# A change to a kernel

A Trainium2 kernel in raw Bass. Each change is traced through the code before it is run; then its result is given, and at the end why.

## The inputs

From the reference program:

~~~python
D_MODEL = 1024
BATCH = 1
SEQ = 256
DEPTH = 2
N_MEM = 256
HEAD_DIM = 64
SWA_HEADS = 8
SWA_KV_HEADS = 2
SWA_GROUP = SWA_HEADS // SWA_KV_HEADS
WINDOW = 128
SB_HEADS = 8
SB_BLOCK = 128
HGRN_HEAD_DIM = 128
HGRN_HEADS = D_MODEL // HGRN_HEAD_DIM
HGRN_CHUNK = 32
XA_HEADS = 4
XA_HEAD_DIM = D_MODEL // XA_HEADS
D_FF = 128 * ((8 * D_MODEL // 3 + 127) // 128)
CONV_WIDTH = 3
ROPE_THETA = 10000.0
EPS = 1e-6
N_EVEN = (DEPTH + 1) // 2
N_ODD = DEPTH // 2
SWA_Q_W = SWA_HEADS * HEAD_DIM
SWA_KV_W = SWA_KV_HEADS * HEAD_DIM
SB_W = SB_HEADS * HEAD_DIM
AB_IN = SWA_Q_W + 2 * SWA_KV_W + 3 * SB_W
AB_OUT = SWA_Q_W + SB_W
N_MIXERS = 2
POOL_WINDOWS = (2, 4, 8, 16)
POOL_GROUPS = len(POOL_WINDOWS)
POOL_GROUP_DIM = D_MODEL // POOL_GROUPS
N_HEADS = 16
N_KV_GROUPS = 4
HEADS_PER_GROUP = N_HEADS // N_KV_GROUPS
HEAD_DIM_2 = D_MODEL // N_HEADS
Q_DIM = N_HEADS * HEAD_DIM_2
KV_DIM = N_KV_GROUPS * HEAD_DIM_2
N_BRANCHES = 3
CMP_STRIDE = 16
CMP_BLOCK = 2 * CMP_STRIDE
def setup_inputs(seed=0):
    out = dict(first_inputs(seed))
    for name, value in second_inputs(seed + 1).items():
        if name != "x":
            out[name + "_2"] = value
    return out
def setup_inputs(seed=0):
    import zlib
    import numpy as np
    out = dict(_drawn_inputs(seed))
    spreads = {}
    factors = {'norm_cross': 8.0,
     'norm_mem': 5.31,
     'swa_q_norm': 5.954,
     'swa_k_norm': 7.579,
     'hgrn_o_norm': 3.441,
     'xa_q_norm': 8.0,
     'xa_k_norm': 7.681,
     'nsa_pe_k_2': 23.017,
     'nsa_pe_v_2': 3.737,
     'swa_sinks': 8.0}
    for name, (base, spread) in spreads.items():
        noise = np.random.default_rng([zlib.crc32(name.encode()), seed]).standard_normal(out[name].shape)
        drawn = base * np.exp(spread * noise) if base else spread * noise
        out[name] = __import__('jax').numpy.asarray(drawn.astype(out[name].dtype))
    for name, factor in factors.items():
        out[name] = (out[name] * factor).astype(out[name].dtype)
    return out
~~~

## The kernel

This version passes the check below. Parts that the changes do not touch are left out, as marked.

~~~python
from contextlib import ExitStack
import concourse.bass as bass
import numpy as np
from concourse import mybir
F32 = mybir.dt.float32
F32R = mybir.dt.float32r
I32 = mybir.dt.int32
U32 = mybir.dt.uint32
ALU = mybir.AluOpType
ACT = mybir.ActivationFunctionType
AX = mybir.AxisListType.X
P = 128
T = 256
D = 1024
NB = D // P
BLK = T
SLOT = 16 * P
QUARTERS = 4
BANKS = 3
RAWS = 6
DEPTH = 4
# ... lines 22 to 24 left out
HALF = MOE_FF // 2
ALPHA = 4.0 ** 0.25
NCMP = 15
MASKED = -1.0e30
HG_LEVELS = 7
ROUND = 1.5 * 2.0 ** 23
_C1 = 6.28125
_C2 = round((2.0 * np.pi - _C1) * 2.0 ** 20) / 2.0 ** 20
TWO_PI = (_C1, _C2, 2.0 * np.pi - _C1 - _C2)
PI = 3.1415925
# ... lines 35 to 41 left out
    for layer in range(2):
# ... lines 43 to 49 left out
    for part in range(2):
# ... lines 51 to 63 left out
FIRST = SLOTS - 8 * PER_EXPERT
AHEAD = 3
STREAM = SLOTS + DEPTH
CONST = {}
# ... lines 68 to 75 left out
PARAM = {}
# ... lines 77 to 81 left out
    PARAM[_name] = (_at, _n)
    _at += _n
N_PARAM = _at
def build(nc, stream, x_in, mem_in, pos_in, params, consts, stage_consts, w1_in, out):
    ctx = ExitStack()
    with ctx:
# ... lines 88 to 90 left out
        def sb(name, cols, dt=F32):
            at = used[0]
# ... lines 93 to 96 left out
        def over(name, first, cols, dt=F32, skip=0):
            return nc.alloc_sbuf_tensor_at(name, [P, cols], dt, offset=placed[first] + skip * 4)
        def sem(name):
            return ctx.enter_context(nc.semaphore(name))
        raw = [sb(f"raw{i}", SLOT) for i in range(RAWS)]
# ... lines 102 to 104 left out
        hh = sb("hh", NB * BLK, F32R)
        hl = sb("hl", NB * BLK, F32R)
        ahi = sb("ahi", HALF * BLK, F32R)
        alo = sb("alo", HALF * BLK, F32R)
        hf = sb("hf", NB * BLK)
        rstd = sb("rstd", BLK)
        const = sb("const", N_CONST)
        par = sb("par", N_PARAM)
        stage = sb("stage", 1024)
        zero = sb("zero", P, F32R)
        small = sb("small", 640)
# ... lines 116 to 119 left out
        hg_values = over("hg_values", "ahi", 2048)
# ... lines 121 to 124 left out
        ident_r = over("ident_r", "const", P, F32R)
        rope_tmp = over("rope_tmp", "alo", 4 * BLK)
        sb_z = over("sb_z", "alo", 3072)
        ps = ctx.enter_context(nc.psum_tensor("ps", [P, 8, 512], F32))
        assert used[0] <= nc.sbuf_base, (used[0], nc.sbuf_base)
        def C(name, a=0, n=None):
            at, size = CONST[name]
            return const[:, at + a:at + (size if n is None else a + n)]
        def R(name, a=0, n=1):
            return par[:, PARAM[name][0] + a:PARAM[name][0] + a + n]
        def W(block, n=1):
            return work[:, block * BLK:(block + n) * BLK]
        def Wc(col, n):
            return work[:, col:col + n]
        def xb(b, n=1):
            return x[:, b * BLK:(b + n) * BLK]
        def banks(b, n=2):
            return ps[:, b:b + n, :].rearrange("p b c -> p (b c)")
        def r3(ap, b):
            return ap.rearrange("p (b c) -> p b c", b=b)
        raw_loaded = [sem(f"raw_loaded{i}") for i in range(RAWS)]
        hi_ready = sem("hi_ready")
        lo_ready = [sem(f"lo_ready{i}") for i in range(RAWS)]
        slot_used = sem("slot_used")
        banks_drained = sem("banks_drained")
# ... lines 150 to 152 left out
        acc_drained = sem("acc_drained")
        dve_step = sem("dve_step")
        act_step = sem("act_step")
# ... lines 156 to 161 stand in the diff
        w1_loaded = sem("w1_loaded")
# ... lines 163 to 168 stand in the diff
        rstd_ready = sem("rstd_ready")
        mean_ready = sem("mean_ready")
        norm_scaled = sem("norm_scaled")
        hi_done = sem("hi_done")
        ln_centred = sem("ln_centred")
        x_ready = sem("x_ready")
        h_ready = sem("h_ready")
# ... lines 176 to 209 left out
        d_ready = sem("d_ready")
# ... lines 211 to 216 stand in the diff
        hg_turned = sem("hg_turned")
        hg_kept = sem("hg_kept")
# ... lines 219 to 309 left out
        CMP_LANE = 66
        CMP_COLS = (20 * BLK, 24 * BLK)
# ... lines 312 to 316 left out
        HG_OUT = [W((2 * s + 8) if s < 4 else (2 * s - 8 if s < 8 else 2 * s), 2) for s in range(16)]
        SCORE_BANK = (0, 6)
        ident = ident_r[:, :].bitcast(F32)
# ... lines 320 to 327 left out
            return 2 + 2 * (u % 2)
# ... lines 329 to 334 stand in the diff
        def xa_bank(pair):
# ... lines 336 to 369 left out
        def wait_lo(eng, g, e=0):
            eng.wait_ge(lo_ready[g % RAWS], e * (PER_EXPERT // RAWS) + (g // RAWS + 1))
        def few_flag(eng):
            eng.wait_ge(few_ready, 1)
# ... lines 374 to 384 stand in the diff
                sp.dma_start(raw[g % RAWS][:, :], stream[source]).then_inc(raw_loaded[g % RAWS], 16)
            def expert_slot(g):
                part, s = divmod(g - FIRST, HALF + HALF // 2)
                return (g - s % 2, s % 2) if s < HALF else (g, None)
            for g in range(RAWS, FIRST):
                load(g, source_of(g))
            with sp.Fori(0, EXPERTS) as e:
                for g in range(FIRST, FIRST + PER_EXPERT):
                    sp.wait_ge(slot_used, e * PER_EXPERT + (g + 1 - RAWS))
                    at, half = expert_slot(g)
                    to = raw[g % RAWS]
                    if half is None:
                        sp.dma_start(to[:, :], stream[e * PER_EXPERT + at]).then_inc(raw_loaded[g % RAWS], 16)
# ... lines 398 to 408 left out
        def _(pool):
            def split_lo(g, e=0, odd=0):
                pool.wait_ge(hi_ready, e * PER_EXPERT + (g + 1))
                nc.gpsimd.tensor_tensor(wlo[g % RAWS][:, :], raw[g % RAWS][:, :], whi[hi_at(g, odd)][:, :].bitcast(F32),
                                        ALU.subtract).then_inc(lo_ready[g % RAWS], 1)
# ... lines 414 to 426 left out
        def _(act):
            chain = [0]
            def link(ins):
                chain[0] += 1
                ins.then_inc(act_step, 1)
                act.wait_ge(act_step, chain[0])
            def split_hi(g, e=0, odd=0):
                act.wait_ge(raw_loaded[g % RAWS], e * (16 * PER_EXPERT // RAWS) + 16 * (g // RAWS + 1))
                if g >= DEPTH:
                    act.wait_ge(slot_used, e * PER_EXPERT + (g - DEPTH + 1))
                nc.scalar.activation(whi[hi_at(g, odd)][:, :], raw[g % RAWS][:, :], ACT.Copy).then_inc(hi_ready, 1)
            def split_phase(name, then=None):
                ph = PHASES[name]
                for s in range(ph.n):
                    split_hi(ph.g + s + DEPTH)
                    if then is not None and s in then:
                        then[s]()
            def load_log_exp():
                act.preload_act_table_set("natural_log_exp_and_others")
            def norm_act(n, count, eps):
                act.wait_ge(sums_ready, n + 1)
                link(nc.scalar.activation(rstd[:, :], ps[:, 7, 0:BLK], ACT.Ln, scale=1.0 / count, bias=eps_ap(eps)))
                nc.scalar.activation(rstd[:, :], rstd[:, :], ACT.Exp, scale=-0.5).then_inc(rstd_ready, 1)
            def round_quarter(c, src):
                nc.scalar.activation(hh[:, c * 512:(c + 1) * 512], src[:, c * 512:(c + 1) * 512], ACT.Copy).then_inc(hi_done, 1)
# ... lines 452 to 459 stand in the diff
                    act.wait_ge(ln_centred, QUARTERS * i + c + 1)
                    nc.scalar.activation(hf[:, c * 512:(c + 1) * 512], x[:, c * 512:(c + 1) * 512], ACT.Square).then_inc(squares_ready, 1)
# ... lines 462 to 468 stand in the diff
                    if c and not last:
                        act.wait_ge(x_ready, QUARTERS * i + c)
                        round_quarter(c - 1, x)
            def eps_ap(eps):
                return C("eps6") if eps == 1e-6 else C("eps5")
# ... lines 474 to 485 left out
            def softmax_act(kind, u0, between=None):
# ... lines 487 to 491 left out
                for step in range(len(us) + 2):
                    if step < len(us):
                        exponentials(kind, u0 + step, P * key_tiles(kind, us[step][1]), SCORE_BANK[(u0 + step) % 2])
                    if step >= 2:
# ... lines 496 to 499 left out
                        nc.scalar.activation(r3(PT[u % 2], 4)[:, :, 0:nk], r3(banks(2), 4)[:, :, 0:nk], ACT.Copy).then_inc(pt_copied, 1)
                    if between is not None and step in between:
# ... lines 502 to 512 stand in the diff
                            gate = Wc(512 * ((ph.g + s) % BANKS), BLK)
                            act.wait_ge(banks_drained, ph.e + s + 1)
                            nc.scalar.activation(gate, gate, ACT.Silu).then_inc(gate_act, 1)
                        else:
                            silu_gate(ph, s)
                        split_hi(ph.g + s + DEPTH)
                    if i == 2:
                        load_log_exp()
            def silu_gate(ph, s):
# ... lines 522 to 524 left out
                nc.scalar.activation(Wc(512 * bank, BLK), ps[:, bank, 0:BLK], ACT.Silu).then_inc(gate_act, 1)
            def xa_act(layer, before):
# ... lines 527 to 549 left out
                for s in range(12):
# ... lines 551 to 566 left out
                    if s == 9:
# ... lines 568 to 570 left out
                        load_log_exp()
                    if s == 10:
                        keep_values(1)
                keep_values(2)
# ... lines 575 to 592 stand in the diff
                nc.scalar.activation(SB_T[u], SB_T[u], ACT.Exp, scale=-1.0).then_inc(sb_exp, 1)
            softmax_act("swa", SWA_U, {u - 1: lambda u=u: sb_small(u) for u in range(4)})
# ... lines 595 to 597 left out
            for u in range(4):
                act.wait_ge(d_ready, u + 1)
                at_least(act, sb_pv_done, u - 1)
# ... lines 601 to 612 stand in the diff
            def gates_of_f():
                act.wait_ge(banks_drained, hg.e + 4)
                nc.scalar.activation(W(32, 8), W(8, 8), ACT.Sigmoid, scale=-1.0)
                nc.scalar.activation(W(8, 8), W(8, 8), ACT.Sigmoid).then_inc(hg_sig, 1)
            def log_decays():
# ... lines 618 to 620 left out
                for h in range(8):
                    ins = nc.scalar.activation(HG_D[0][:, h * BLK:(h + 1) * BLK], W(8 + h), ACT.Ln,
                                               scale=small[:, 440 + h:441 + h], bias=small[:, 432 + h:433 + h])
# ... lines 624 to 626 left out
            def decay_factors(k):
# ... lines 628 to 631 left out
                    nc.scalar.activation(hg_tiles(d)[:, :, 1, :], hg_tiles(W(8, 8))[:, :, 1, :], ACT.Exp).then_inc(hg_e, 1)
# ... lines 633 to 643 stand in the diff
                    log_decays()
                if s == 9:
                    act.wait_ge(hg_s, 3)
                    nc.scalar.activation(HG_A[:, :, 1, :], r3(banks(4), 8), ACT.Copy).then_inc(hg_a, 1)
                if 6 <= s <= 13 and s != 8:
                    decay_factors(s - 4 if s < 8 else s - 5)
# ... lines 650 to 656 stand in the diff
            def out_squares(c):
                act.wait_ge(hg_o, c + 1)
                nc.scalar.activation(hf[:, c * 512:(c + 1) * 512], ps[:, c, :], ACT.Square).then_inc(hg_osq, 1)
            def out_log(c):
                act.wait_ge(hg_osum, c + 1)
                nc.scalar.activation(W(8 + 2 * c, 2), ps[:, 4 + c, :], ACT.Ln, scale=1.0 / 128, bias=C("eps6")).then_inc(hg_ln, 1)
            def out_rstd(c):
# ... lines 664 to 670 stand in the diff
            out_log(0)
# ... lines 672 to 785 left out
        def _(pe):
# ... lines 787 to 791 left out
            def keep_warm(bank, n):
                for _ in range(n):
                    mm(ps[:, bank, 0:BLK], zero[:, :], zero[:, :].unsqueeze(1).to_broadcast([P, 2, P]), start=True, stop=True)
# ... lines 795 to 814 left out
            def proj_pe(name, h, then=None, idle=0, norm=None):
                ph = PHASES[name]
                for s in range(ph.n):
                    proj_slot(ph, s, h=h, idle=0 if s else idle, norm=None if s else norm)
                    if then is not None and s in then:
                        then[s]()
# ... lines 821 to 856 left out
            def norm_pe(n):
                sums_pe(hf, 7, lambda c: pe.wait_ge(squares_ready, QUARTERS * n + c + 1)).then_inc(sums_ready, 1)
# ... lines 859 to 881 left out
            def softmax_pe(kind, u0, o0, q_at, k_at, v_at, cmp=None, between=None):
                us = units(kind)
                branches = 2 if kind == "nsa" else 1
                for step in range(len(us) + 3):
                    if step < len(us):
# ... lines 887 to 898 left out
                        for h in range(4):
                            at = place(kind, h)
# ... lines 901 to 917 left out
                    if step >= 3:
# ... lines 919 to 932 left out
                        for h in range(4):
                            at = 2 * place(kind, h)
# ... lines 935 to 939 left out
            def xa_pe(layer, h):
# ... lines 941 to 1009 left out
                products(0)
# ... lines 1011 to 1019 stand in the diff
                    last = mm(ps[:, 3 + b // 2, (b % 2) * 256:(b % 2 + 1) * 256], C("ones64"), W(18 + b), start=True, stop=True)
                last.then_inc(head_sums, 1)
            def swa_half_turns():
                pe.wait_ge(rope_in, 1)
                for b in range(5):
                    last = mm(ps[:, 3 + b // 2, (b % 2) * 256:(b % 2 + 1) * 256], C("rot"), W(b), start=True, stop=True)
                last.then_inc(rope_rot, 1)
            def swa_key_copies():
                pe.wait_ge(heads_ready, 1)
# ... lines 1029 to 1035 stand in the diff
                for b in range(4):
                    last = turn(ps[:, 5 + tt, b * P:(b + 1) * P], W(14 + b)[:, tt * P:(tt + 1) * P])
            last.then_inc(v_turned, 1)
# ... lines 1039 to 1044 stand in the diff
                    rows = slice(64 * h, 64 * h + 64)
                    for kt in range(2):
# ... lines 1047 to 1069 left out
            for u in range(4):
# ... lines 1071 to 1074 left out
                for h in range(2):
                    for kt in range(2):
                        last = mm(ps[64 * h:64 * h + 64, 4 + 2 * (o % 2), 0:256], Wc(9728 + kt * 512 + (2 * u + h) * 64, 64),
                                  PT[u % 2][:, h * 512 + kt * 256:h * 512 + (kt + 1) * 256], start=(kt == 0), stop=(kt == 1))
                last.then_inc(sb_pv_done, 1)
            proj_pe("ab_out", 2, {1: lambda: norm_pe(1)})
# ... lines 1081 to 1088 stand in the diff
                for tt in range(2):
# ... lines 1090 to 1092 left out
            def hg_scores(k):
                lv, d = HG_ROUNDS[k], HG_D[k % 3]
                pairs = [(0, 1)] if lv == 0 else [(0, 0), (1, 1)]
                if k == 0:
                    pe.wait_ge(hg_kf, 1)
                    pe.wait_ge(banks_drained, hg.e + 8)
# ... lines 1099 to 1108 left out
                last.then_inc(hg_s, 1)
            def after_hg_slot(s):
# ... lines 1111 to 1117 stand in the diff
            pe.wait_ge(hg_a, len(HG_ROUNDS) - 1)
            pe.wait_ge(hg_kept, 4)
            A = lambda h, n: Wc(10240 + h * 384 + n * P, P)
            V = lambda h, t: hg_values[:, t * 1024 + h * P:t * 1024 + (h + 1) * P]
# ... lines 1122 to 1185 left out
            def hidden_layers():
# ... lines 1187 to 1189 left out
                for br in range(2):
                    for j in range(16):
                        at = CMP_COLS[br] + j % 8 * CMP_LANE + j // 8
# ... lines 1193 to 1204 left out
            def compressed_scores():
# ... lines 1206 to 1208 left out
                for qt in range(2):
                    for h in range(16):
                        g, rows = h // 4, slice(64 * (h % 2), 64 * (h % 2) + 64)
                        at = (qt * 8 + h // 2 % 2 * 4 + g) * NCMP
# ... lines 1213 to 1300 left out
            def few_gu(gu, s, e, q):
# ... lines 1302 to 1306 left out
                for c in range(NB // 2):
                    n = e % 2 * NB + s % 2 * 4 + c
                    at = slice(n * P, (n + 1) * P)
# ... lines 1310 to 1422 left out
        def _(dve):
            chain, order = [0], [dve_step]
            V = nc.vector
            def step(ins):
                chain[0] = chain[0] + 1
                ins.then_inc(order[0], 1)
            def sync():
                dve.wait_ge(order[0], chain[0])
            def link(ins):
                step(ins)
                sync()
            def split_lo(g, e=0, odd=0):
                dve.wait_ge(hi_ready, e * PER_EXPERT + (g + 1))
                V.tensor_tensor(wlo[g % RAWS][:, :], raw[g % RAWS][:, :], whi[hi_at(g, odd)][:, :].bitcast(F32),
                                ALU.subtract).then_inc(lo_ready[g % RAWS], 1)
# ... lines 1438 to 1448 stand in the diff
            def proj_add(name, alpha=1.0, square=False, then=None):
                ph = PHASES[name]
                for s in range(ph.n):
                    split_lo(ph.g + s + AHEAD)
                    drain(ph, s, lambda bank, s: V.scalar_tensor_tensor(
                        out=xs(s), in0=xs(s), scalar=alpha, in1=ps[:, bank, :], op0=ALU.mult, op1=ALU.add))
                    if square:
                        dve.wait_ge(banks_drained, ph.e + s + 1)
# ... lines 1457 to 1459 left out
                dve.wait_ge(banks_drained, ph.e + ph.n)
# ... lines 1461 to 1466 left out
            def all_squares(src):
                for c in range(QUARTERS):
                    squares(src, c)
# ... lines 1470 to 1479 left out
            def to_hi(src):
                return lambda c: step(V.tensor_copy(q4(hh, c), q4(src, c)))
            def to_lo(src):
                return lambda c: V.tensor_tensor(q4(hl, c), q4(src, c), q4(hh, c).bitcast(F32), ALU.subtract).then_inc(h_ready, 1)
            def split_h(src):
# ... lines 1485 to 1490 stand in the diff
                    if c < QUARTERS:
                        for b in (2 * c, 2 * c + 1):
                            ins = V.scalar_tensor_tensor(out=hf[:, b * BLK:(b + 1) * BLK], in0=src[:, b * BLK:(b + 1) * BLK],
                                                         scalar=R(gain, at + b), in1=rstd[:, :], op0=ALU.mult, op1=ALU.mult)
                        ins.then_inc(norm_scaled, 1)
                    if c:
                        dve.wait_ge(hi_done, QUARTERS * HI_AT[n] + c)
                        low_quarter(c - 1, hf)
# ... lines 1499 to 1527 left out
            def normalise(kind, u, g, qt, br):
# ... lines 1529 to 1533 left out
                if kind == "nsa":
                    at = 64 + qt * 48 + g * 12
# ... lines 1536 to 1560 left out
            def evacuate(o, blocks, col, bank, width=P):
                b0, n = blocks
                view = lambda t: t[:, :].rearrange("p (b c) -> p b c", b=NB)[:, b0:b0 + n, col:col + width]
# ... lines 1564 to 1570 stand in the diff
                    if ph.kind == "down":
                        for s in range(ph.n):
                            split_lo(ph.g + s + AHEAD)
                        continue
                    first = 0 if i == 0 else HALF
                    for s in range(ph.n):
# ... lines 1577 to 1580 left out
                        if conv:
# ... lines 1582 to 1597 left out
                            ins.then_inc(banks_drained, 1)
                            split_lo(ph.g + s + AHEAD)
                            dve.wait_ge(banks_drained, ph.e + s + 1)
                            dve.wait_ge(gate_act, ph.a + s + 1)
                            link(V.tensor_tensor(f, buf[:, 0:BLK], buf[:, BLK:2 * BLK], ALU.mult))
                        else:
                            split_lo(ph.g + s + AHEAD)
                            dve.wait_ge(gate_act, ph.a + s + 1)
                            V.tensor_tensor(f, buf[:, 0:BLK], ps[:, bank, BLK:2 * BLK], ALU.mult).then_inc(banks_drained, 1)
                            dve.wait_ge(banks_drained, ph.e + s + 1)
                        split_act(s, f)
                for c in range(QUARTERS):
                    if c < QUARTERS - 1:
# ... lines 1611 to 1618 stand in the diff
                link(V.tensor_copy(ahi[:, at], f))
                V.tensor_tensor(alo[:, at], f, ahi[:, at].bitcast(F32), ALU.subtract).then_inc(act_ready, 1)
            def xa(layer, before):
                mem, kv, u0 = W(24, 8), PHASES[f"kv{layer}"], XA_U[layer]
                out = PHASES[before]
                def mem_halves():
                    mem_to_hi = lambda c: step(V.tensor_copy(alo[:, c * 512:(c + 1) * 512], q4(mem, c)))
                    lo_at = lambda c: alo[:, 2048 + c * 512:2560 + c * 512] if c < 3 else ahi[:, 2048:2560]
                    mem_to_lo = lambda c: V.tensor_tensor(lo_at(c), q4(mem, c), alo[:, c * 512:(c + 1) * 512].bitcast(F32),
                                                          ALU.subtract).then_inc(h_ready, 1)
# ... lines 1629 to 1652 left out
                def keep(s):
                    at = 2 * s if s < 4 else (16 + 2 * (s - 4) if s < 8 else 8 + 2 * (s - 8))
                    drain(kv, s, lambda bank, s: V.tensor_copy(W(at, 2), ps[:, bank, :]))
                for s in range(12):
# ... lines 1657 to 1674 left out
                    if 4 <= s < 8:
# ... lines 1676 to 1678 left out
                        V.tensor_tensor(q4(hf, s - 4), W(16 + 2 * (s - 4), 2), W(16 + 2 * (s - 4), 2), ALU.mult).then_inc(xa_squares, 1)
                for pair in range(2):
# ... lines 1681 to 1683 left out
                    V.memset(small[:, 638 + pair:639 + pair], 0.0).then_inc(h_ready, 2)
                proj_add(f"o{layer}", square=True)
            def attention_whole(outputs):
                dve.wait_ge(o_drained, outputs)
                V.memset(small[:, 639:640], 0.0).then_inc(h_ready, QUARTERS)
            def rope(dst, rot_ps, n, cos, sin, tmp):
                wide = lambda t: t.unsqueeze(1).to_broadcast([P, n, t.shape[-1]])
# ... lines 1691 to 1720 stand in the diff
            def swa_normed():
                dve.wait_ge(head_rstd, 1)
                step(V.scalar_tensor_tensor(out=W(0, 4), in0=W(0, 4), scalar=R("swa_q"), in1=W(23, 4), op0=ALU.mult, op1=ALU.mult))
                V.scalar_tensor_tensor(out=W(4), in0=W(4), scalar=R("swa_k"), in1=W(27), op0=ALU.mult, op1=ALU.mult).then_inc(rope_in, 1)
            def swa_rope():
# ... lines 1726 to 1728 left out
                dve.wait_ge(sines_ready, 1)
                rope(W(0, 5), banks(3, 3)[:, 0:5 * BLK], 5, W(34), W(33), W(28, 5)).then_inc(heads_ready, 1)
# ... lines 1731 to 1737 stand in the diff
            V.tensor_copy(W(38, 4), banks(5)).then_inc(v_copied, 1)
            dve.wait_ge(stage_loaded, 16)
            def sb_masked(u):
                dve.wait_ge(z_ready, u + 1)
                V.tensor_tensor(r3(SB_Z[u], 2), r3(banks(sb_bank(u)), 2), stage[:, 512:1024].unsqueeze(1).to_broadcast([P, 2, 512]),
                                ALU.add).then_inc(z_masked, 1)
# ... lines 1744 to 1746 left out
            for st in range(9):
                if st < 4:
                    u = st
                    dve.wait_ge(soft_ready, u + 1)
                    V.scalar_tensor_tensor(out=SB_T[u], in0=SB_Z[u], scalar=0.0, in1=SB_T[u], op0=ALU.max, op1=ALU.add).then_inc(sp_ready, 1)
                if 1 <= st < 5:
                    u = st - 1
                    dve.wait_ge(cs_ready, u + 1)
                    V.tensor_tensor(SB_Z[u], SB_Z[u], banks(2 * (u % 2)), ALU.subtract).then_inc(d_ready, 1)
# ... lines 1756 to 1759 left out
                    evacuate(o, (4 + u, 1), 0, 4 + 2 * (o % 2), BLK)
# ... lines 1761 to 1768 stand in the diff
            dve.wait_ge(hg_lb_exp, 1)
            link(V.tensor_tensor(small[:, 440:448], small[:, 416:424], small[:, 424:432], ALU.add))
# ... lines 1771 to 1779 stand in the diff
            def hg_keys():
# ... lines 1781 to 1785 left out
            def scan_decays():
                dve.wait_ge(hg_log, 1)
                sync()
                V.tensor_tensor_scan(W(8, 8), hf[:, :], HG_D[0], 0.0, ALU.mult, ALU.add).then_inc(hg_scan, 1)
# ... lines 1790 to 1815 left out
            def keep(k):
# ... lines 1817 to 1819 left out
                at = 0 if lv == "diag" else lv
# ... lines 1821 to 1823 left out
                for tt in range(2):
                    ins = V.copy_predicated(HG_A[:, :, 2 * tt, :], mask.unsqueeze(1).to_broadcast([P, 8, P]),
                                            hg_tiles(banks(4, 4))[:, :, tt, :])
                    if tt == 0:
                        if k == len(HG_ROUNDS) - 1:
                            ins.then_inc(hg_first_half, 1)
# ... lines 1830 to 1839 stand in the diff
                    scan_decays()
# ... lines 1841 to 1847 left out
                if s in (6, 7):
# ... lines 1849 to 1854 stand in the diff
                step(V.scalar_tensor_tensor(out=W(16 + 2 * c, 2), in0=ps[:, c, :], scalar=R("o_norm"), in1=W(24 + 2 * c, 2),
                                            op0=ALU.mult, op1=ALU.mult))
            def normed(c):
                dve.wait_ge(hg_orstd, c + 1)
                V.tensor_tensor(W(16 + 2 * c, 2), W(16 + 2 * c, 2), W(8 + 2 * c, 2), ALU.mult).then_inc(norm_scaled, 1)
            def out_low(c):
                dve.wait_ge(hi_done, QUARTERS * HI_AT["hg"] + c + 1)
# ... lines 1862 to 2189 left out
def _constants():
# ... lines 2191 to 2220 left out
    ang = lane * t[None].astype(np.float32)
    nsa = np.concatenate([by_query(k <= q), np.cos(ang), np.sin(ang)], 1)
    stages = [attn, np.concatenate(levels, 1), pool, nsa]
    return consts, np.stack([np.asarray(s, np.float32) for s in stages])
def _stream(v):
    parts = [_block_slots(v["ab_w_in"][0]), _block_slots(v["ab_w_out"][0])]
    for layer in range(2):
# ... lines 2228 to 2238 left out
def kernel(**inputs):
# ... lines 2240 to 2242 left out
    stream = _stream(v)
# ... lines 2244 to 2255 left out
    params = np.concatenate([p[n] for n in PARAM], 1)
# ... lines 2257 to 2272 left out
~~~

## The check

Each version is built for the chip and then run in the instruction-level simulator with its race detector on. The run must end, and the outputs must be finite and agree with the reference within bounds. A version can fail by a data race, a semaphore race, a deadlock, NaN or inf, wrong values, a read of memory that it has not written, or a refusal by the build. The simulator fills memory that was never written with NaN and refuses most reads of bytes that still belong to an earlier tile.

## Change 1, to the kernel above

~~~diff
--- before.py
+++ after.py
@@ -156,6 +156,7 @@
         last_step = sem("last_step")
         params_loaded = sem("params_loaded")
         x_loaded = sem("x_loaded")
+        gain_loaded = sem("gain_loaded")
         positions_loaded = sem("positions_loaded")
         stage_loaded = sem("stage_loaded")
         mem_loaded = sem("mem_loaded")
@@ -163,6 +164,7 @@
         angles_ready = sem("angles_ready")
         sines_ready = sem("sines_ready")
         zero_ready = sem("zero_ready")
+        ident_ready = sem("ident_ready")
         out_stored = sem("out_stored")
         squares_ready = sem("squares_ready")
         sums_ready = sem("sums_ready")
@@ -211,6 +213,8 @@
         a_ready = sem("a_ready")
         sb_pv_done = sem("sb_pv_done")
         hg_lb = sem("hg_lb")
+        hg_rstd_ps = sem("hg_rstd_ps")
+        hg_rstd_kept = sem("hg_rstd_kept")
         hg_lb_exp = sem("hg_lb_exp")
         hg_lb_ready = sem("hg_lb_ready")
         hg_scan = sem("hg_scan")
@@ -329,6 +333,8 @@
         def key_tiles(kind, qt):
             return 1 if kind != "xa" and qt == 0 else 2
         HI_AT = {0: 0, 2: 1, 3: 2, 4: 3, "hg": 4, 6: 5, 7: 6, "pool": 7, "ln0": 8, "ln1": 9}
+        SCALED_AT = {2: 0, 3: 1, "hg": 2, 6: 3, 7: 4, "ln": 5}
+        HG_RSTD = 448
         POOL_PAD = 16
         def pool_sums(i):
             return Wc(4352 * i, NB * (POOL_PAD + BLK)).rearrange("p (b t) -> p b t", b=NB)
@@ -374,11 +380,15 @@
             return eng.value_load(few[0:1, 0:1]) > 0
         @block.sync
         def _(sp):
+            gains = PARAM["norm_mix"][1]
             sp.dma_start(x[:, :], x_in).then_inc(x_loaded, 16)
+            sp.dma_start(par[:, 0:gains], params[:, 0:gains]).then_inc(gain_loaded, 16)
+            for k in range(2):
+                sp.dma_start(raw[k][:, :], stream[k]).then_inc(raw_loaded[k], 16)
             sp.dma_start(const[:, :], consts).then_inc(params_loaded, 16)
-            sp.dma_start(par[:, :], params).then_inc(params_loaded, 16)
+            sp.dma_start(par[:, gains:], params[:, gains:]).then_inc(params_loaded, 16)
             sp.dma_start(Wc(10752, 256).bitcast(I32), pos_in).then_inc(positions_loaded, 16)
-            for k in range(RAWS):
+            for k in range(2, RAWS):
                 sp.dma_start(raw[k][:, :], stream[k]).then_inc(raw_loaded[k], 16)
             def load(g, source):
                 sp.wait_ge(slot_used, g + (1 - RAWS))
@@ -452,8 +462,14 @@
             def rms_act(n):
                 norm_act(n, D, 1e-6)
                 for c in range(QUARTERS):
-                    act.wait_ge(norm_scaled, QUARTERS * HI_AT[n] + c + 1)
+                    act.wait_ge(norm_scaled, QUARTERS * SCALED_AT[n] + c + 1)
                     round_quarter(c, hf)
+            def round_gained(c, at):
+                for b in (2 * c, 2 * c + 1):
+                    ins = nc.scalar.activation(hh[:, b * BLK:(b + 1) * BLK], xb(b), ACT.Copy, scale=R("norm_mix", at + b))
+                ins.then_inc(hi_done, 1)
+            def x_squares(c):
+                nc.scalar.activation(hf[:, c * 512:(c + 1) * 512], x[:, c * 512:(c + 1) * 512], ACT.Square).then_inc(squares_ready, 1)
             def layer_norm_act(i):
                 last = i >= 2
                 for c in range(QUARTERS):
@@ -462,7 +478,7 @@
                 norm_act(8 + i, D, 1e-5)
                 for c in range(QUARTERS + 1):
                     if c < QUARTERS:
-                        act.wait_ge(norm_scaled, QUARTERS * (7 + i) + c + 1)
+                        act.wait_ge(norm_scaled, QUARTERS * (SCALED_AT["ln"] + i) + c + 1)
                         for b in (2 * c, 2 * c + 1):
                             ins = nc.scalar.activation(xb(b), xb(b), ACT.Identity, bias=R("ln_b", 8 * i + b))
                         ins.then_inc(x_ready, 1)
@@ -502,11 +518,14 @@
                         between[step]()
                 if kind != "swa":
                     load_log_exp()
-            def ffn_act(layer, conv):
+            def ffn_act(layer, conv, before_last=None):
                 for i in range(4):
                     ph = PHASES[f"ffn{layer}_{i}"]
                     if ph.kind == "down":
-                        split_phase(ph.name)
+                        for s in range(ph.n):
+                            if before_last is not None and i == 3 and s == ph.n - 1:
+                                before_last()
+                            split_hi(ph.g + s + DEPTH)
                         continue
                     for s in range(ph.n):
                         if conv:
@@ -575,18 +594,29 @@
                 keep_turned(1)
                 keep_values(3, (kv.g + 10) % BANKS)
                 split_phase(f"o{layer}")
-            for g in range(DEPTH):
+            act.wait_ge(x_loaded, 16)
+            act.wait_ge(gain_loaded, 16)
+            for c in range(QUARTERS):
+                round_gained(c, 0)
+            split_hi(0)
+            for c in range(QUARTERS):
+                x_squares(c)
+            for g in range(1, DEPTH):
                 split_hi(g)
             act.dma_start(stage[:, :], stage_consts[STAGE["attn"]]).then_inc(stage_loaded, 16)
-            act.wait_ge(angles_ready, 1)
-            nc.scalar.activation(W(33, 2), W(33, 2), ACT.Sin).then_inc(sines_ready, 1)
             load_log_exp()
-            rms_act(0)
+            act.wait_ge(params_loaded, 32)
+            def first_rstd():
+                norm_act(0, D, 1e-6)
+            def sines():
+                act.wait_ge(angles_ready, 1)
+                nc.scalar.activation(W(33, 2), W(33, 2), ACT.Sin).then_inc(sines_ready, 1)
+                load_log_exp()
             def swa_rstd():
                 act.wait_ge(head_sums, 1)
                 link(nc.scalar.activation(W(23, 5), banks(3, 3)[:, 0:5 * BLK], ACT.Ln, scale=1.0 / 64, bias=C("eps6")))
                 nc.scalar.activation(W(23, 5), W(23, 5), ACT.Exp, scale=-0.5).then_inc(head_rstd, 1)
-            split_phase("ab_in", {3: swa_rstd})
+            split_phase("ab_in", {0: first_rstd, 1: sines, 3: swa_rstd})
             def sb_small(u):
                 act.wait_ge(z_masked, u + 1)
                 link(nc.scalar.activation(SB_T[u], SB_Z[u], ACT.Abs))
@@ -601,12 +631,14 @@
                 nc.scalar.activation(PT[u % 2], SB_Z[u], ACT.Exp).then_inc(a_ready, 1)
             xa_act(0, "ab_out")
             rms_act(3)
-            ffn_act(0, True)
+            def hg_input():
+                for c in range(QUARTERS):
+                    act.wait_ge(acc_drained, c + 1)
+                    round_gained(c, 8)
+            ffn_act(0, True, hg_input)
+            for c in range(QUARTERS):
+                x_squares(c)
             act.dma_start(stage[:, :], stage_consts[STAGE["hgrn"]]).then_inc(stage_loaded, 16)
-            for c in range(QUARTERS):
-                act.wait_ge(acc_drained, c + 1)
-                nc.scalar.activation(hf[:, c * 512:(c + 1) * 512], x[:, c * 512:(c + 1) * 512], ACT.Square).then_inc(squares_ready, 1)
-            rms_act(4)
             act.wait_ge(hg_lb, 1)
             nc.scalar.activation(small[:, 416:432], small[:, 400:416], ACT.Exp).then_inc(hg_lb_exp, 1)
             hg = PHASES["hg_in"]
@@ -633,11 +665,16 @@
                 else:
                     nc.scalar.activation(d, d, ACT.Exp).then_inc(hg_e, 1)
             for s in range(hg.n):
-                if s >= 8:
+                if 8 <= s < 12:
                     act.wait_ge(slot_used, hg.g + s + 1)
                     act.wait_ge(banks_drained, hg.e + s)
                     nc.scalar.activation(HG_OUT[s], ps[:, (hg.g + s) % BANKS, :], ACT.Copy).then_inc(banks_drained, 1)
                 split_hi(hg.g + s + DEPTH)
+                if s == 0:
+                    norm_act(4, D, 1e-6)
+                if s == 2:
+                    act.wait_ge(hg_rstd_ps, 1)
+                    nc.scalar.activation(small[:, HG_RSTD:HG_RSTD + 2], ps[:, 7, 256:258], ACT.Copy).then_inc(hg_rstd_kept, 1)
                 if s == 3:
                     gates_of_f()
                 if s == 4:
@@ -650,7 +687,12 @@
                 if 10 <= s <= 13:
                     j = s - 10
                     act.wait_ge(hg_turned, j + 1)
-                    nc.scalar.activation(r3(hg_values[:, :], 2)[:, :, j * 256:(j + 1) * 256], r3(ps[:, 3, :], 2), ACT.Copy).then_inc(hg_kept, 1)
+                    act.wait_ge(hg_rstd_kept, 1)
+                    for tt in range(2):
+                        ins = nc.scalar.activation(hg_values[:, tt * 1024 + j * 256:tt * 1024 + (j + 1) * 256],
+                                                   ps[:, 3, tt * 256:(tt + 1) * 256], ACT.Copy,
+                                                   scale=small[:, HG_RSTD + tt:HG_RSTD + tt + 1])
+                    ins.then_inc(hg_kept, 1)
             act.wait_ge(banks_drained, hg.e + hg.n)
             nc.scalar.activation(W(24, 8), W(24, 8), ACT.Silu).then_inc(hg_gate, 1)
             load_log_exp()
@@ -664,7 +706,7 @@
                 act.wait_ge(hg_ln, c + 1)
                 nc.scalar.activation(W(8 + 2 * c, 2), W(8 + 2 * c, 2), ACT.Exp, scale=-0.5).then_inc(hg_orstd, 1)
             def out_round(c):
-                act.wait_ge(norm_scaled, QUARTERS * HI_AT["hg"] + c + 1)
+                act.wait_ge(norm_scaled, QUARTERS * SCALED_AT["hg"] + c + 1)
                 round_quarter(c, W(16, 8))
             out_squares(0)
             out_squares(1)
@@ -1011,9 +1053,11 @@
                 turn_values(3, (kv.g + 10) % BANKS)
                 products(1)
                 proj_pe(f"o{layer}", h + 2)
-            pe.wait_ge(params_loaded, 32)
             pe.wait_ge(zero_ready, 1)
-            norm_pe(0)
+            keep_warm(7, 85)
+            def first_sums():
+                pe.wait_ge(params_loaded, 32)
+                norm_pe(0)
             def swa_sums():
                 pe.wait_ge(head_sq, 1)
                 for b in range(5):
@@ -1029,7 +1073,7 @@
                 for g in range(2):
                     last = mm(ps[:, 3, g * 256:(g + 1) * 256], C(f"dup{g}"), W(4), start=True, stop=True)
                 last.then_inc(dup_ready, 1)
-            proj_pe("ab_in", 1, idle=10, norm=0, then={3: swa_sums, 5: swa_half_turns, 7: swa_key_copies})
+            proj_pe("ab_in", 1, then={0: first_sums, 3: swa_sums, 5: swa_half_turns, 7: swa_key_copies})
             pe.wait_ge(banks_drained, PHASES["ab_in"].e + PHASES["ab_in"].n)
             for tt in range(2):
                 turn(ps[:, 4, tt * P:(tt + 1) * P], W(5)[:, tt * P:(tt + 1) * P])
@@ -1039,6 +1083,7 @@
             pe.wait_ge(dup_copied, 1)
             pe.wait_ge(v_copied, 1)
             pe.wait_ge(mask_rounded, 1)
+            pe.wait_ge(ident_ready, 1)
             def sb_scores(u):
                 at_least(pe, z_masked, u - 1)
                 for h in range(2):
@@ -1081,8 +1126,12 @@
             xa_pe(0, 3)
             norm_pe(3)
             ffn_pe(0, 6, norm=3, idle=18)
-            norm_pe(4)
             hg = PHASES["hg_in"]
+            def hg_rstd_columns():
+                pe.wait_ge(rstd_ready, 5)
+                for tt in range(2):
+                    last = mm(ps[:, 7, 256 + tt:257 + tt], rstd[:, tt * P:(tt + 1) * P], C("ident", 0, 1), start=True, stop=True)
+                last.then_inc(hg_rstd_ps, 1)
             def hg_turn_values(j):
                 pe.wait_ge(banks_drained, hg.e + 9 + j)
                 at_least(pe, hg_kept, j)
@@ -1111,7 +1160,8 @@
                 hg_scores(s - 7)
                 if 9 <= s <= 12:
                     hg_turn_values(s - 9)
-            proj_pe("hg_in", 7, idle=18, norm=4, then={s: lambda s=s: after_hg_slot(s) for s in range(7, hg.n)})
+            proj_pe("hg_in", 7, then={0: lambda: norm_pe(4), 1: hg_rstd_columns,
+                                      **{s: lambda s=s: after_hg_slot(s) for s in range(7, hg.n)}})
             pe.wait_ge(banks_drained, hg.e + hg.n)
             keep_warm(0, 10)
             pe.wait_ge(hg_first_half, 1)
@@ -1438,11 +1488,13 @@
             def drain(ph, s, write):
                 dve.wait_ge(slot_used, ph.g + s + 1)
                 write((ph.g + s) % BANKS, s).then_inc(banks_drained, 1)
-            def proj_copy(name, b0, then=None):
+            def proj_scaled(name, n, then=None):
                 ph = PHASES[name]
                 for s in range(ph.n):
                     split_lo(ph.g + s + AHEAD)
-                    drain(ph, s, lambda bank, s: V.tensor_copy(Wc(s * 512 + b0 * BLK, 512), ps[:, bank, :]))
+                    if s == 0:
+                        dve.wait_ge(rstd_ready, n + 1)
+                    drain(ph, s, lambda bank, s: times_rstd(W(2 * s, 2), bank))
                     if then is not None and s in then:
                         then[s]()
                 dve.wait_ge(banks_drained, ph.e + ph.n)
@@ -1485,6 +1537,15 @@
                 staged(to_hi(src), to_lo(src))
             def low_quarter(c, src):
                 to_lo(src)(c)
+            def low_gained(n, c, at):
+                dve.wait_ge(hi_done, QUARTERS * HI_AT[n] + c + 1)
+                for b in (2 * c, 2 * c + 1):
+                    cols = slice(b * BLK, (b + 1) * BLK)
+                    ins = V.scalar_tensor_tensor(out=hl[:, cols], in0=x[:, cols], scalar=R("norm_mix", at + b), in1=hh[:, cols].bitcast(F32),
+                                                 op0=ALU.mult, op1=ALU.subtract)
+                ins.then_inc(h_ready, 1)
+            def times_rstd(out_ap, bank):
+                return V.tensor_tensor(r3(out_ap, 2), r3(ps[:, bank, :], 2), rstd[:, :].unsqueeze(1).to_broadcast([P, 2, BLK]), ALU.mult)
             def rms_norm(n, src, gain, at):
                 dve.wait_ge(rstd_ready, n + 1)
                 for c in range(QUARTERS + 1):
@@ -1564,7 +1625,7 @@
                 src = banks(bank)[:, 0:n * width].rearrange("p (b c) -> p b c", b=n)
                 link(V.tensor_copy(view(hh), src))
                 V.tensor_tensor(view(hl), src, view(hh).bitcast(F32), ALU.subtract).then_inc(o_drained, 1)
-            def conv_ffn(layer, l, alpha):
+            def conv_ffn(layer, l, alpha, after=None):
                 conv = l is not None
                 for i in range(4):
                     ph = PHASES[f"ffn{layer}_{i}"]
@@ -1611,8 +1672,13 @@
                         dve.wait_ge(acc_ready, (QUARTERS - 1) * layer + c + 1)
                     else:
                         dve.wait_ge(slot_used, ph.g + ph.n)
+                    if after is not None and c == QUARTERS - 1:
+                        after(0)
                     V.scalar_tensor_tensor(out=xs(c), in0=xs(c), scalar=alpha, in1=ps[:, 3 + c, :], op0=ALU.mult,
                                            op1=ALU.add).then_inc(acc_drained, 1)
+                if after is not None:
+                    for c in range(1, QUARTERS):
+                        after(c)
                 dve.wait_ge(acc_drained, QUARTERS * (layer + 1))
             def split_act(s, f):
                 at = slice(s * BLK, (s + 1) * BLK)
@@ -1691,30 +1757,32 @@
                 link(V.tensor_tensor(r3(tmp, n), r3(rot_ps, n), wide(sin), ALU.mult))
                 link(V.tensor_tensor(r3(dst, n), r3(dst, n), wide(cos), ALU.mult))
                 return V.tensor_tensor(dst, dst, tmp, ALU.add)
-            V.memset(zero[:, :].bitcast(F32), 0.0)
+            V.memset(zero[:, :].bitcast(F32), 0.0).then_inc(zero_ready, 1)
+            dve.wait_ge(x_loaded, 16)
+            dve.wait_ge(gain_loaded, 16)
+            for c in range(QUARTERS):
+                low_gained(0, c, 0)
+            for g in range(AHEAD):
+                split_lo(g)
             dve.wait_ge(params_loaded, 32)
-            V.tensor_copy(ident_r[:, :], C("ident")).then_inc(zero_ready, 1)
+            V.tensor_copy(ident_r[:, :], C("ident")).then_inc(ident_ready, 1)
             def round_mask(loads):
                 dve.wait_ge(stage_loaded, 16 * loads)
                 V.tensor_copy(mask_r[:, :], stage[:, 0:512]).then_inc(mask_rounded, 1)
-            dve.wait_ge(positions_loaded, 16)
-            ang, turns, pos = W(43), W(44), W(42)
-            link(V.tensor_copy(ang, pos.bitcast(I32)))
-            link(V.tensor_scalar(ang, ang, C("invf"), None, ALU.mult))
-            link(V.tensor_scalar(turns, ang, float(1.0 / (2.0 * np.pi)), ROUND, ALU.mult, ALU.add))
-            link(V.tensor_scalar(turns, turns, ROUND, None, ALU.subtract))
-            for part in TWO_PI:
-                link(V.scalar_tensor_tensor(out=ang, in0=turns, scalar=-part, in1=ang, op0=ALU.mult, op1=ALU.add))
-            link(V.tensor_scalar(W(33), ang, PI, -PI, ALU.min, ALU.max))
-            link(V.tensor_scalar(ang, ang, float(np.pi / 2), None, ALU.add))
-            link(V.tensor_scalar(turns, ang, PI, float(-2 * np.pi), ALU.is_gt, ALU.mult))
-            link(V.tensor_tensor(ang, ang, turns, ALU.add))
-            V.tensor_scalar(W(34), ang, PI, -PI, ALU.min, ALU.max).then_inc(angles_ready, 1)
-            dve.wait_ge(x_loaded, 16)
-            all_squares(x)
-            for g in range(AHEAD):
-                split_lo(g)
-            rms_norm(0, x, "norm_mix", 0)
+            def angles():
+                dve.wait_ge(positions_loaded, 16)
+                ang, turns, pos = W(43), W(44), W(42)
+                link(V.tensor_copy(ang, pos.bitcast(I32)))
+                link(V.tensor_scalar(ang, ang, C("invf"), None, ALU.mult))
+                link(V.tensor_scalar(turns, ang, float(1.0 / (2.0 * np.pi)), ROUND, ALU.mult, ALU.add))
+                link(V.tensor_scalar(turns, turns, ROUND, None, ALU.subtract))
+                for part in TWO_PI:
+                    link(V.scalar_tensor_tensor(out=ang, in0=turns, scalar=-part, in1=ang, op0=ALU.mult, op1=ALU.add))
+                link(V.tensor_scalar(W(33), ang, PI, -PI, ALU.min, ALU.max))
+                link(V.tensor_scalar(ang, ang, float(np.pi / 2), None, ALU.add))
+                link(V.tensor_scalar(turns, ang, PI, float(-2 * np.pi), ALU.is_gt, ALU.mult))
+                link(V.tensor_tensor(ang, ang, turns, ALU.add))
+                V.tensor_scalar(W(34), ang, PI, -PI, ALU.min, ALU.max).then_inc(angles_ready, 1)
             def swa_squares():
                 dve.wait_ge(banks_drained, 3)
                 V.tensor_tensor(W(18, 5), W(0, 5), W(0, 5), ALU.mult).then_inc(head_sq, 1)
@@ -1731,7 +1799,7 @@
             def swa_keys_copied():
                 dve.wait_ge(dup_ready, 1)
                 V.tensor_copy(W(35, 2), ps[:, 3, :]).then_inc(dup_copied, 1)
-            proj_copy("ab_in", 0, {1: lambda: round_mask(1), 2: swa_squares, 4: swa_normed, 6: swa_rope, 8: swa_keys_copied})
+            proj_scaled("ab_in", 0, {0: angles, 1: lambda: round_mask(1), 2: swa_squares, 4: swa_normed, 6: swa_rope, 8: swa_keys_copied})
             step(V.tensor_scalar(W(6, 4), W(6, 4), 64 ** -0.5, None, ALU.mult))
             dve.wait_ge(v_turned, 1)
             step(V.tensor_copy(W(37), ps[:, 4, 0:256]))
@@ -1761,8 +1829,7 @@
             attention_whole(SB_O + 4)
             xa(0, "ab_out")
             rms_norm(3, x, "norm_ffn", 0)
-            conv_ffn(0, 0, 1.0)
-            rms_norm(4, x, "norm_mix", 8)
+            conv_ffn(0, 0, 1.0, lambda c: low_gained(4, c, 8))
             link(V.tensor_tensor(small[:, 408:416], R("lb", 0, 8), R("lb", 8, 8), ALU.max))
             step(V.tensor_tensor(small[:, 400:408], R("lb", 0, 8), small[:, 408:416], ALU.subtract))
             V.tensor_tensor(small[:, 408:416], R("lb", 8, 8), small[:, 408:416], ALU.subtract).then_inc(hg_lb, 1)
@@ -1771,9 +1838,6 @@
             link(V.reciprocal(small[:, 440:448], small[:, 440:448]))
             link(V.tensor_tensor(small[:, 432:440], small[:, 424:432], small[:, 440:448], ALU.mult))
             V.tensor_scalar(small[:, 440:448], small[:, 432:440], -1.0, 1.0, ALU.mult, ALU.add).then_inc(hg_lb_ready, 1)
-            dve.wait_ge(h_ready, QUARTERS * 7)
-            link(V.memset(hf[:, :], 1.0))
-            step(V.memset(hf[:, 0:NB * BLK:P], 0.0))
             step(V.memset(W(40, 12), 0.0))
             hg = PHASES["hg_in"]
             b, q, key = W(8, 8), W(0, 8), W(32, 8)
@@ -1830,10 +1894,18 @@
                         else:
                             step(ins)
                 ins.then_inc(hg_a, 1)
+            def gate_drain(s):
+                dve.wait_ge(banks_drained, hg.e + s)
+                drain(hg, s, lambda bank, s: times_rstd(HG_OUT[s], bank))
             for s in range(hg.n):
                 split_lo(hg.g + s + AHEAD)
+                if s == 0:
+                    dve.wait_ge(rstd_ready, 5)
                 if s < 8:
-                    drain(hg, s, lambda bank, s: V.tensor_copy(HG_OUT[s], ps[:, bank, :]))
+                    drain(hg, s, lambda bank, s: times_rstd(HG_OUT[s], bank))
+                if s == 1:
+                    link(V.memset(hf[:, :], 1.0))
+                    step(V.memset(hf[:, 0:NB * BLK:P], 0.0))
                 if s == 4:
                     hg_keys()
                 if s == 5:
@@ -1849,6 +1921,9 @@
                     decays(s - 4)
                 if 9 <= s <= 13:
                     decays(s - 5)
+                if s >= 13:
+                    gate_drain(s - 1)
+            gate_drain(15)
             keep(8)
             def gated(c):
                 dve.wait_ge(hg_osq, c + 1)
~~~

### Trace

**Step 1, the hunks in order.**
- Semaphores: adds `gain_loaded`, `ident_ready`, `hg_rstd_ps`, `hg_rstd_kept`.
- Tables: adds `SCALED_AT` and `HG_RSTD = 448`, columns 448:450 of `small`.
- SP: `par` is loaded in two pieces, and `raw[0..1]` are loaded before `const`.
- ACT helpers: `rms_act` and `layer_norm_act` use new `norm_scaled` bases. `round_gained` (`x` to `hh`) and `x_squares` (`x` to `hf`) are new, and `ffn_act` takes `before_last`.
- ACT start: rounds `x*gain`, squares, and moves Ln/Exp and Sin inside `ab_in`.
- ACT hg: rounds before the last FFN slot, drains only slots 8..11, copies bank 7 columns 256:258, scales the turned values.
- PE: `keep_warm(7, 85)`, sums after slot 0, an `ident_ready` wait, `hg_rstd_columns` after hg slot 1.
- DVE helpers: `proj_copy` becomes `proj_scaled`; `low_gained`, `times_rstd`, `conv_ffn(after)` are new.
- DVE start: zero, low halves, ident, then angles inside `ab_in`.
- DVE hg: drains scale by `rstd`, the `hf` memsets move to s=1, `gate_drain` handles slots 12..15.

**Step 2, split parameter load.** `gains = PARAM["norm_mix"][1]` is a size, so 0:gains is the gain only if `norm_mix` sits at column 0. The dictionary's lines are left out. The two DMAs cover disjoint columns and together all of `par`. `params_loaded` reaches 32 from `const` plus the rest. ACT and DVE wait `gain_loaded` 16 before `R("norm_mix", ...)`, and ACT waits `params_loaded` 32 before its first `C("eps6")`.

**Step 3, the start.** ACT waits `x_loaded`, then raises `hi_done` 1..4. DVE `low_gained(0,c,0)` waits 0+c+1 and raises `h_ready` to 4, the former total. ACT `split_hi(0)` needs only `raw_loaded[0]`, and the squares raise `squares_ready` to 4. `split_hi(1..3)` have g below DEPTH, so no `slot_used` wait. PE runs slot 0 with `h_ready` and `lo_ready`, then `first_sums`. ACT at s=0 runs `split_hi(4)` with `slot_used` 1, then waits `sums_ready` 1. DVE does `split_lo(0..2)`, ident, `split_lo(3)` (`hi_ready` 4), then `rstd_ready` 1. No circle is present.

**Step 4, can Sin block?** ACT at s=1 waits `slot_used` 2, then `angles_ready`. DVE runs `angles` straight after draining slot 0, which needs only `slot_used` 1 and `rstd_ready` 1. PE reaches slots 1 and 2 without a drain. Angles writes W(33), W(34), W(43), W(44), while `proj_scaled` fills W(0..17). Rope at s=6 waits `sines_ready`.

**Step 5, zero and ident.** `zero_ready` now comes with the zero memset, all that `keep_warm` reads. Bank 7 then gets PE sums from the same engine. The value turn before `ident_ready` may read `ident_r`, but it waits `banks_drained` for the whole of `ab_in`. Those DVE increments follow the ident copy on a strict FIFO engine, and an `ident_ready` wait stands before `sb_scores`.

**Step 6, algebra.** `hh+hl` is x·gain, and each output column is one token. `rstd[:, :]` broadcast over [P,2,256] multiplies by the token's factor, so the factored norm is right. `W(2 * s, 2)` equals the old column s·512. One PSUM and one SBUF input are legal for VectorE. ScalarE takes scale as a per-partition pointer; whether the builder treats Copy differently the Trainium skill does not fully say, beyond its own operand handling.

**Step 7, `norm_scaled` totals.** Norms 0 and 4 no longer increment. The sequence becomes 2, 3, hg, 6, 7 at bases 0..4, then layer norms at 5, agreeing with the old 7 less two. `hi_done` keeps ten groups because `round_gained` increments once per quarter.

**Step 8, FFN tail deadlock?** In the last down phase ACT enters `hg_input` before its last `split_hi`. Its highest slot so far is ph.g+ph.n+2, making `hi_ready` ph.g+ph.n+3. DVE's last `split_lo` wants (ph.g+ph.n-1+3)+1, the same number. DVE therefore reaches the accumulator loop. It drains c=0,1,2, then waits `slot_used` ph.g+ph.n, which PE can supply from slots already split. `after(0)` waits `hi_done` 13, given after `acc_drained` 1. Then c=3 raises `acc_drained` to 4, releasing ACT. The count is exact and it closes.

**Step 9, hazards there.** `hh` is rewritten while PE does the down phase, which reads `ahi`/`alo`, and `hl` after it; gate/up phases come earlier on PE. `low_gained` reads `x(c)` written by DVE, and the `hi_done` wait passes through ACT's `acc_drained` wait, so the write is visible.

**Step 10, removed `h_ready` wait before the `hf` memset.** The remaining reader of `hf` is `norm_pe(4)`. DVE waits `rstd_ready` 5 at s=0, which follows `sums_ready` 5; the memset is at s=1. The scan's `sync()` covers the stepped memset.

**Step 11, bank 7 columns.** `hg_rstd_columns` waits `rstd_ready` 5, so ACT's Ln has finished reading bank 7. `lhsT` is [128,128] and the moving operand [128,1], giving out[t] = rstd[0,t], with `start=True` clearing bits harmlessly. ACT copies at s=2. Scores first write bank 7 after slot 7, behind `hg_kf`. The printed `gates_of_f` at ACT s=3 precedes the keys, whose wait on `hg_sig` is in left-out lines. The f gates feed the keys, so that wait is needed by the passing code.

**Step 12, values.** Slots 8..11 stay raw. After turning, tokens are partitions, so `scale=small[:, HG_RSTD + tt...]` is right; block tt lands at tt·1024+j·256 as before. ACT waits `hg_rstd_kept` for its own write. Other uses of columns 448:450 meanwhile are not printed.

**Step 13, gate drains.** ACT s=11 raises `banks_drained` to hg.e+12. DVE s=13 waits 12 and `slot_used` 13 and raises 13, which PE slot 15 needs for its bank. Its `split_lo` of hg.g+16 needs ACT s=12, gated by PE slot 12. At s=14 DVE needs ACT s=13 and PE slot 13; at s=15 it needs ACT s=14 and PE slot 14. After the loop slot 15 drains. Increments from the two engines are ordered by the hg.e+s wait. ACT waits hg.e+16 before Silu on W(24,8). `rstd` is not overwritten within the phase.

**Step 14, weighing.** No fault appears in the printed lines. The riskiest changes are the FFN-tail handshake, closed by the exact `hi_ready` count, and the `hf` memset, closed by `dve.wait_ge(rstd_ready, 5)`. Unseen: the place of `norm_mix`, other callers of `proj_copy`, and Copy with a pointer scale. The forecast is a pass.

Verdict before the run: it passes the check (chance of passing: 82 in 100).

### Result

The version read memory that it had not written, or went out of bounds.

~~~text
RuntimeError: Attempt to read data for sbuf tensor const_72 (id: 30) accessed memory that's potentially conflicting with
  - ident_r_86 (line 98, 
~~~

## Trying a fix

The message refuses a read through `const_72` (id 30) because the bytes conflict with `ident_r_86`, allocated at line 98, where `over` stands; the rest is cut. `ident_r` lies over the first 128 columns of `const`. DVE writes it once with `V.tensor_copy(ident_r[:, :], C("ident"))`, whose read comes before the write and is legal. From then on these bytes belong to `ident_r`. The change adds `hg_rstd_columns`, run after hg slot 1, whose moving operand `C("ident", 0, 1)` reads them under the old name. No other printed line reads `C("ident")` after the copy. The repair can supply the same column under its present owner. The existing view `ident = ident_r[:, :].bitcast(F32)` does that, with no further memory. PE has already waited `ident_ready` by then.

~~~diff
--- before.py
+++ after.py
@@ -1131,5 +1131,5 @@
                 pe.wait_ge(rstd_ready, 5)
                 for tt in range(2):
-                    last = mm(ps[:, 7, 256 + tt:257 + tt], rstd[:, tt * P:(tt + 1) * P], C("ident", 0, 1), start=True, stop=True)
+                    last = mm(ps[:, 7, 256 + tt:257 + tt], rstd[:, tt * P:(tt + 1) * P], ident[:, 0:1], start=True, stop=True)
                 last.then_inc(hg_rstd_ps, 1)
             def hg_turn_values(j):
~~~

The operand `ident[:, 0:1]` keeps shape [128, 1] and dtype F32, and holds the same 1 and zeros, so each output is still `rstd[0, t]`. No count or space changes. The stopped run had not judged what follows: `small` columns 448:450 against left-out lines, the moved `hf` memsets, and the gate drains of slots 12 to 15. Their printed waits close, so a pass is likelier than a second fault. Chance of passing: 77 in 100.

The patched version passed the check.

The run confirms that the ownership conflict is gone and that the check finds no second fault behind it; the patched version was not run on a chip. The patch only quiets the check: the matmul very likely reads the same bytes under another name, and nothing of the change is given up. That `C("ident")` starts at column 0, and that `ident_r` is written once, rests partly on left-out lines.

## Why change 1 failed

The deciding rule is that the check refuses most reads of bytes through a tensor once another tensor placed over them has written them, unless they have been written again through the first. It comes from the check's text and the message. Before the change the copy's own read preceded that write, and the alias served later readers.

With the identity at column 0 of `const`, which is likely, both operands are the same bytes, so a chip would likely compute the same result (not run).

The trace in hindsight. Step 11 is the one that went wrong. It examined `hg_rstd_columns` for bank 7, matmul shape and the formula giving `rstd[0,t]`, and took for granted that `C("ident", 0, 1)` was still readable under the name `const`. Step 5 had just discussed the copy into `ident_r`, yet only as a question of semaphores, and never compared the two tensors' addresses.

Step 14's forecast of a pass was therefore wrong, and so was its sentence "No fault appears in the printed lines". Its list of unseen risks also left this alias off, though the printed lines show it. The `hi_ready` count of step 8 holds on recount: both sides are ph.g+ph.n+3.

To carry over. When a change adds a read of bytes that two tensors share, such as a tensor and one placed on it by `over(...)`, find the last write to those bytes before the read and see through which tensor it went. The simulator refuses most reads through the old name even where the values would be identical.
